# A change to a kernel

A Trainium2 kernel in Tile for eight cores. Each change is traced through the code before it is run; then its result is given, and at the end why.

## The inputs

From the reference program:

~~~python
D_MODEL = 1024
BATCH = 1
SEQ = 2048
DEPTH = 1
HEAD_DIM = 64
N_MIXERS = 4
GROUP_WIDTH = D_MODEL // N_MIXERS
N_GROUP_HEADS = GROUP_WIDTH // HEAD_DIM
MIX_WIDTH = N_MIXERS * GROUP_WIDTH
N_IN_SLICES = 13
IN_WIDTH = N_IN_SLICES * GROUP_WIDTH
DILATED_PAIRS = ((128, 1), (512, 4), (2048, 16))
ATT_BLOCK = 128
SGU_CHUNK = 128
POOL_SIZES = (2, 4, 8, 16)
POOL_CH = GROUP_WIDTH // len(POOL_SIZES)
RET_CHUNK = 128
NORM_EPS = 1e-6
kernel_name = "hymba_hybrid_dilated_sgu_pool_retention"
_drawn_inputs = setup_float32
def setup_float32(seed: int = 0) -> dict:
    key = jax.random.key(0)
    ks = jax.random.split(key, 12)
    f32 = jnp.float32
    nrm = lambda k, shape: jax.random.normal(k, shape, f32)
    return {
        "x": nrm(ks[0], (BATCH, SEQ, D_MODEL)),
        "pre_g": 1.0 + 0.05 * nrm(ks[1], (DEPTH, D_MODEL)),
        "w_in": nrm(ks[2], (DEPTH, D_MODEL, IN_WIDTH)) * D_MODEL ** -0.5,
        "sgu_g": 1.0 + 0.05 * nrm(ks[3], (DEPTH, GROUP_WIDTH)),
        "sgu_w": nrm(ks[4], (DEPTH, N_GROUP_HEADS, SGU_CHUNK, SGU_CHUNK)) * SGU_CHUNK ** -0.5,
        "sgu_b": 1.0 + 0.05 * nrm(ks[5], (DEPTH, N_GROUP_HEADS, SGU_CHUNK)),
        "pool_w": nrm(ks[6], (DEPTH, len(POOL_SIZES), POOL_CH, POOL_CH)) * POOL_CH ** -0.5,
        "pool_scale": 1.0 + 0.1 * nrm(ks[7], (DEPTH, GROUP_WIDTH)),
        "ret_g": 1.0 + 0.05 * nrm(ks[8], (DEPTH, GROUP_WIDTH)),
        "w_out": nrm(ks[9], (DEPTH, MIX_WIDTH, D_MODEL)) * MIX_WIDTH ** -0.5,
        "post_g": 1.0 + 0.05 * nrm(ks[10], (DEPTH, D_MODEL)),
    }
def setup_float32(seed=0):
    import zlib
    import numpy as np
    out = dict(_drawn_inputs(seed))
    spreads = {}
    factors = {}
    for name, (base, spread) in spreads.items():
        noise = np.random.default_rng([zlib.crc32(name.encode()), seed]).standard_normal(out[name].shape)
        drawn = base * np.exp(spread * noise) if base else spread * noise
        out[name] = __import__('jax').numpy.asarray(drawn.astype(out[name].dtype))
    for name, factor in factors.items():
        out[name] = (out[name] * factor).astype(out[name].dtype)
    return out
def setup_inputs():
    return {k: jnp.asarray(v).astype(jnp.bfloat16) for k, v in setup_float32(0).items()}
~~~

## The kernel

This version passes the check below. Parts that the changes do not touch are left out, as marked.

~~~python
from contextlib import ExitStack
import ml_dtypes
import numpy as np
import concourse.bass as bass
import concourse.tile as tile
from concourse import mybir
from concourse.masks import make_identity
from concourse.libnrt import PhysicalAddress, get_dma_mask_from_physical, logical_to_physical_core_id
ALL8 = ("core_a", "core_b", "hbm")
BF = mybir.dt.bfloat16
F32 = mybir.dt.float32
AF = mybir.ActivationFunctionType
OP = mybir.AluOpType
NEG = -1e30
EPS = 1e-6
SL = {n: i for i, n in enumerate(
    ("aq", "ak", "av", "ag", "bu", "bv", "bg", "cx", "cg", "dq", "dk", "dv", "dg"))}
# ... lines 18 to 44 left out
    for hf in range(2):
# ... lines 46 to 54 left out
def _percore():
    blocks, aug = [], []
    off = {}
    for c in range(8):
# ... lines 59 to 73 left out
        for name, u0 in (("1", -64), ("1z", 0)):
# ... lines 75 to 78 left out
            cols["cap" + name] = np.concatenate([m1[:, 0:128].T, m1[:, 128:256].T], 1)
# ... lines 80 to 84 left out
        for cc in range(c):
            co[cc] = g256 ** (c - 1 - cc)
# ... lines 87 to 107 left out
def kernel(tc: tile.TileContext, ins: dict, outs: list) -> None:
    nc = tc.nc
    groups = [list(range(8))]
    ctab, coff = _common()
    ptab, poff, atab = _percore()
    ctab_d = nc.inline_tensor(ctab, name="ctab")
    ptab_d = nc.inline_tensor(ptab, name="ptab")
    atab_d = nc.inline_tensor(atab, name="atab")
    g128 = np.exp(128 * np.log(1.0 - np.exp2(-5.0 - np.arange(4))))
    with ExitStack() as es:
        sb = es.enter_context(tc.sbuf_pool(name="sb", bufs=1))
        rot = es.enter_context(tc.sbuf_pool(name="rot", bufs=3))
# ... lines 120 to 127 stand in the diff
            return pmm.tile([128, 512], F32, tag="mm", name="mm")
        def sbank():
            return pss.tile([128, 512], F32, tag="s", name="s")
        idt = sb.tile([128, 128], BF, name="idt")
        make_identity(nc, idt[:])
        ident = idt[:]
# ... lines 134 to 137 left out
        wz = sb.tile([128, 512], BF, name="wz")
        nc.vector.memset(wz[:], 0.0)
        wps = sbank()
        def warm_up(n):
# ... lines 142 to 149 stand in the diff
        xin = ins["x"]
        load(out=xt[:, 0, :], in_=xin[0, 0:128, :])
# ... lines 152 to 161 stand in the diff
        pt = sb.tile([128, ptab.shape[2]], BF, name="pt")
        qx = sb.tile([128, 1024], BF, name="qx")
        kx = sb.tile([128, 2, 1024], BF, name="kx")
        at = atab_d[bass.ds(pid, 1), :, :].rearrange("o p f -> (o p) f")
# ... lines 166 to 168 left out
        ct = sb.tile([128, ctab.shape[1]], BF, name="ct")
        c1 = coff["zeta"][0] + coff["zeta"][1]
        load(out=ct[:, 0:c1], in_=ctab_d[:, 0:c1])
        sguw = sb.tile([128, 4, 128], BF, name="sguw")
        sgug = sb.tile([128, 256], BF, name="sgug")
        sgb = sb.tile([128, 2, 128], BF, name="sgb")
        plw = sb.tile([128, 2, 128], BF, name="plw")
# ... lines 176 to 186 stand in the diff
            load(out=sgug[:], in_=ins["sgu_g"][0, :].partition_broadcast(128))
            for g in range(4):
# ... lines 189 to 199 stand in the diff
        def Pc(k):
            o, w = poff[k]
            return pt[:, o:o + w]
        def rstd_of(dst, ms, n):
            nc.gpsimd.tensor_tensor(out=dst, in0=ms, in1=mhalf[:, 0:n], op=OP.pow)
# ... lines 205 to 214 left out
        xT = sb.tile([128, 8, 256], BF, name="xT")
        vec = sb.tile([128, 12], F32, name="vec")
        def squares(t):
            ja = rot.tile([128, 512], BF, tag="jk", name="jk")
            tc.keep_in_program_order(
                nc.scalar.activation(out=ja[:], in_=xt[:, t, 0:512], func=AF.Square, scale=1.0 / 32,
                                     accum_out=ss[:, t, 0:1]))
            jd = rot.tile([128, 512], BF, tag="pg", name="pg")
            tc.keep_in_program_order(
                nc.vector.tensor_tensor_reduce(out=jd[:], in0=xt[:, t, 512:1024], in1=xt[:, t, 512:1024],
                                               scale=1.0 / 1024, scalar=EPS, op0=OP.mult, op1=OP.add,
                                               accum_out=ss[:, t, 1:2]))
        def transposes(t):
            tps = []
            for pool, tag, k0, k1 in ((pmm, "mm", 0, 5), (pss, "s", 5, 8)):
                tp = pool.tile([128, 1024], BF, tag=tag, name="tp")
                for k in range(k0, k1):
                    tr(tp[:, (k - k0) * 128:(k - k0 + 1) * 128], xt[:, t, k * 128:(k + 1) * 128], ident)
                tps.append(tp)
            return tps
        def scale_x(t, tps):
            tc.keep_in_program_order(
                nc.vector.tensor_tensor(out=xg[:, 0:5, t * 128:(t + 1) * 128],
                                        in0=tps[0][:, 0:640].rearrange("p (k f) -> p k f", k=5),
                                        in1=vec[:, 0:5].unsqueeze(2).to_broadcast([128, 5, 128]), op=OP.mult))
            for k in range(5, 8):
                tc.keep_in_program_order(
                    nc.scalar.activation(out=xg[:, k, t * 128:(t + 1) * 128],
                                         in_=tps[1][:, (k - 5) * 128:(k - 4) * 128],
                                         func=AF.Copy, scale=vec[:, k:k + 1]))
        squares(0)
        vps = pmm.tile([128, 1024], BF, tag="mm", name="vps")
        tr(vps[:, 0:8], vec8[:], ident[0:8, 0:8])
        tc.keep_in_program_order(nc.scalar.activation(out=vec[:, 0:8], in_=vps[:, 0:8], func=AF.Copy))
# ... lines 249 to 254 left out
        nc.vector.tensor_tensor(out=ms[:], in0=ss[:, :, 0], in1=ss[:, :, 1], op=OP.add)
        rstd_of(rs[:], ms[:], 2)
        nc.vector.tensor_copy(out=rhl[:, 0, :], in_=rs[:])
        nc.vector.tensor_tensor(out=rhl[:, 1, :], in0=rs[:], in1=rhl[:, 0, :], op=OP.subtract)
        vaug = sb.tile([128, 46, 128], BF, name="vaug")
# ... lines 260 to 262 left out
        def rms_row():
            ps = sbank()
            for t in range(2):
                for i in range(2):
                    mm(ps[:, t * 128:(t + 1) * 128], lhsT=rhl[:, i, t:t + 1].to_broadcast([128, 128]), rhs=ident,
                       start=i == 0, stop=i == 1)
            nc.scalar.activation(out=RB[:], in_=ps[:, 0:256], func=AF.Copy)
        def lay_out(n, emit):
            banks = []
            for c2, ps in enumerate((bank(), sbank())):
                for k in range(8):
                    mm(ps[:, 0:256], lhsT=W[n][:, k, c2 * 128:(c2 + 1) * 128], rhs=xg[:, k, :],
                       start=k == 0, stop=k == 7)
                banks.append(ps)
            if n == "aq":
                rms_row()
            for c2, ps in enumerate(banks):
                emit(c2, [[x[64 * hp:64 * hp + 64, 0:256].rearrange("p (u b) -> p b u", b=2) for x in (ps, RB)]
                          for hp in range(2)])
        def emit_q(c2, srcs):
            for hp, (src, rb) in enumerate(srcs):
                h = 2 * c2 + hp
                nc.vector.scalar_tensor_tensor(out=sq[:, 2 * h:2 * h + 2, :], in0=src, scalar=0.125, in1=rb,
                                               op0=OP.mult, op1=OP.mult)
        def emit_kv(dt):
            def emit(c2, srcs):
                for hp, (src, rb) in enumerate(srcs):
                    nc.vector.tensor_tensor(out=dt[:, 2 * (2 * c2 + hp), :, :], in0=src, in1=rb, op=OP.mult)
                d = dt[:, 4 * c2:4 * c2 + 4, :, :].rearrange("p (h b) o u -> p h b o u", h=2)
                for o in range(2):
                    nc.scalar.activation(out=d[:, :, 1, o, :], in_=d[:, :, 0, 1 - o, :], func=AF.Copy)
# ... lines 294 to 296 left out
        rbx = RB[:].unsqueeze(1)
        def norm_x(e, k0, k1):
            tc.keep_in_program_order(e.tensor_tensor(out=xT[:, k0:k1, :], in0=xg[:, k0:k1, :],
                                                     in1=rbx.to_broadcast([128, k1 - k0, 256]), op=OP.mult))
        norm_x(nc.gpsimd, 0, 2)
        norm_x(nc.gpsimd, 2, 4)
        lay_out("ak", emit_kv(sk))
# ... lines 304 to 310 stand in the diff
                                                   rearrange="R p S f -> S p (R f)")]
            for i, (d, src) in enumerate(((kd, sk), (vd, sv))):
                incs.append(cc.remote_dma_broadcast_einops(d, src[:], remote_sem=cc.sems[1 + i],
                                                           rearrange="R p S o u -> S p o R u"))
# ... lines 315 to 321 stand in the diff
        yT = tile_of("yT", [128, 8, 256])
        def proj_ch(n):
            ps = bank()
            for c2 in range(2):
                for k in range(8):
                    mm(ps[:, c2 * 256:(c2 + 1) * 256], lhsT=W[n][:, k, c2 * 128:(c2 + 1) * 128],
                       rhs=xT[:, k, :], start=k == 0, stop=k == 7)
                    yield 131
            T["ps"] = ps
        def proj_tok(n):
            ps = bank()
            for t in range(2):
                for k in range(8):
                    mm(ps[:, t * 256:(t + 1) * 256], lhsT=xT[:, k, t * 128:(t + 1) * 128],
# ... lines 336 to 344 stand in the diff
                                 func=AF.Copy)
        def dk_tok():
            tp = pmm.tile([128, 1024], BF, tag="mm", name="tp")
            for t in range(2):
                for c2 in range(2):
                    tr(tp[:, t * 256 + c2 * 128:t * 256 + c2 * 128 + 128], T["dkT"][:, c2, t * 128:(t + 1) * 128], ident)
                    yield 66
            nc.vector.tensor_tensor(out=tile_of("dkz", [128, 2, 256])[:],
                                    in0=tp[:, 0:512].rearrange("p (t c) -> p t c", t=2),
                                    in1=C("zeta").unsqueeze(1).to_broadcast([128, 2, 256]), op=OP.mult)
        def states():
            kvp = bank()
            for t in range(2):
                for h in range(4):
                    for q in (0, 64):
                        mm(kvp[q:q + 64, t * 256 + h * 64:t * 256 + h * 64 + 64],
                           lhsT=T["dkz"][:, t, h * 64:(h + 1) * 64], rhs=T["dv"][:, t, h * 64:(h + 1) * 64],
                           start=True, stop=True)
                        yield 33
            kv0 = tile_of("kv0", [128, 256], F32)
            nc.scalar.activation(out=kv0[:], in_=kvp[:, 0:256], func=AF.Copy)
            Ssend = sb.tile([64, 256], BF, name="Ssend")
            for h in range(4):
                hs = slice(h * 64, (h + 1) * 64)
                nc.vector.scalar_tensor_tensor(out=Ssend[:, hs], in0=kv0[0:64, hs], scalar=float(g128[h]),
                                               in1=kvp[0:64, 256 + h * 64:256 + (h + 1) * 64],
                                               op0=OP.mult, op1=OP.add)
            Sall, halo = tile_of("Sall", [64, 8, 256]), tile_of("halo", [128, 256])
            with tc.collective(replica_groups=groups, shared_outs=[Sall[:], halo[:]], sems=2) as cc:
                inc2 = cc.remote_dma_broadcast_einops(halo[:], T["cx"][112:128, 1, :], remote_sem=cc.sems[1],
                                                      repeat="R p f -> S (R p) f")
                inc = cc.remote_dma_broadcast_einops(Sall[:], Ssend[:], remote_sem=cc.sems[0],
# ... lines 377 to 384 stand in the diff
        def inner():
            dqx = tile_of("dqx", [128, 2, 256])
            nc.gpsimd.tensor_tensor(
                out=dqx[:].rearrange("p c (t i) -> p c t i", t=2),
                in0=T["dqT"][:].rearrange("p c (t i) -> p c t i", t=2),
                in1=C("xi").rearrange("p (c i) -> p c i", c=2).unsqueeze(2).to_broadcast([128, 2, 2, 128]), op=OP.mult)
            innT = tile_of("innT", [128, 2, 2, 256])
            for hp in range(2):
                q = hp * 64
                ps = bank()
                for t in range(2):
                    for h2 in range(2):
                        mm(ps[:, t * 256 + h2 * 128:t * 256 + h2 * 128 + 128],
                           lhsT=T["dkT"][q:q + 64, h2, t * 128:(t + 1) * 128],
                           rhs=T["dqT"][q:q + 64, h2, t * 128:(t + 1) * 128], start=True, stop=True)
                        yield 66
                nc.vector.tensor_tensor(
                    out=innT[:, hp, :, :], in0=ps[:].rearrange("p (t f) -> p t f", t=2),
                    in1=C("decay")[:, hp * 256:(hp + 1) * 256].unsqueeze(1).to_broadcast([128, 2, 256]), op=OP.mult)
        def bv_part():
            yield from proj_tok("bv")
            ps = T["ps"]
            bvn = sb.tile([128, 2, 256], BF, name="bvn")
            st6 = sb.tile([128, 2, 6], F32, name="st6")
            mv = sb.tile([128, 2, 2], F32, name="mv")
            vare = sb.tile([128, 2], F32, name="vare")
            brs = sb.tile([128, 2], F32, name="brs")
            for t in range(2):
                nc.vector.bn_stats(out=st6[:, t, :], in_=ps[:, t * 256:(t + 1) * 256])
                nc.vector.bn_aggr(out=mv[:, t, :], in_=st6[:, t, :])
            nc.vector.tensor_scalar(out=vare[:], in0=mv[:, :, 1], scalar1=EPS, scalar2=None, op0=OP.add)
            rstd_of(brs[:], vare[:], 2)
            for t in range(2):
                nc.vector.tensor_scalar(out=bvn[:, t, :], in0=ps[:, t * 256:(t + 1) * 256], scalar1=mv[:, t, 0:1],
# ... lines 419 to 425 stand in the diff
                yield 66
# ... lines 427 to 448 stand in the diff
                q = (g % 2) * 64
                for t in range(2):
                    o = (g // 2) * 256 + t * 128
                    cs = slice(g * 64, (g + 1) * 64)
                    main = (Pc("bm0") if t == 0 else C("bm"))[:, g * 128:(g + 1) * 128]
                    mm(pl[q:q + 64, o:o + 128], lhsT=cx[:, t, cs], rhs=main, start=True, stop=False)
                    yield 66
                    prevt, tab = (halo[:, cs], Pc("bh")) if t == 0 else (cx[:, 0, cs], C("boff"))
# ... lines 457 to 473 stand in the diff
                yield 131
            prev = tile_of("prev", [128, 2, 256])
            nc.scalar.activation(out=prev[:, 0, :], in_=prevp[:, 0:256], func=AF.Copy)
            for h in range(4):
                hs = slice(h * 64, (h + 1) * 64)
# ... lines 479 to 485 stand in the diff
            for hp in range(2):
                q = hp * 64
                for t in range(2):
                    for h2 in range(2):
                        h = 2 * h2 + hp
                        mm(of_ap(t, h), lhsT=T["innT"][:, hp, t, h2 * 128:(h2 + 1) * 128],
                           rhs=T["dv"][:, t, h * 64:(h + 1) * 64], start=True, stop=False)
                        yield 33
# ... lines 494 to 537 stand in the diff
            for g0 in range(0, 46, 16):
                m = min(16, 46 - g0)
                tp = pmm.tile([128, 1024], BF, tag="mm", name="tp")
                for i in range(m):
                    tr(tp[:, i * 64:(i + 1) * 64], vsrc[g0 + i], ident[0:64, 0:64])
# ... lines 543 to 582 stand in the diff
        def keys1(kt, kb, o):
            return kt[:, o, 64 * kb:64 * kb + 128]
        def keys2(kt, n, r):
            return kt[:, 0, 256 * n + r:256 * n + 256:2]
        def keys3(kt, r):
            return kt[:, 0, r:1024:8]
        mx = sb.tile([128, 24], F32, name="mx")
        def rowmax(src, mask, col, w, rows=slice(0, 128)):
# ... lines 591 to 594 left out
            nc.vector.tensor_tensor_reduce(out=so_, in0=src, in1=mask, scale=1.0, scalar=-3e38,
                                           op0=OP.add, op1=OP.max, accum_out=mx[rows, col:col + 1])
        fill(2600)
        s0 = pot.tile([128, 1024], F32, tag="OT", name="s0")
        def pass1_br1(j):
            s = s0[:, 256 * j:256 * j + 256] if j < 4 else T["s"][:, 256 * (j % 2):256 * (j % 2) + 256]
            sj = s.rearrange("p (o u) -> p o u", o=2)
            for hf in range(2):
                u0 = 128 * j + 64 * hf - 64
                o = 64 if u0 < 0 else 0
                mm(sj[64 * hf:64 * hf + 64, :, o:128], lhsT=qa[:, 128 * j + 64 * hf:128 * j + 64 * hf + 64],
                   rhs=ka[:, :, u0 + o:u0 + 128], start=True, stop=True)
            return j, sj
        def rowmax_br1(j, sj):
            mk = Pc("msk1").rearrange("p (o u) -> p o u", o=2)
            if j == 0:
                rowmax(sj[0:64, :, 64:128], mk[0:64, :, 64:128], j, 128, slice(0, 64))
                rowmax(sj[64:128], mk[64:128], j, 256, slice(64, 128))
            else:
                rowmax(sj, mk, j, 256)
        for js in (range(0, 4), (4, 5), (6, 7)):
            if js[0]:
                T["s"] = sbank()
            for x in [pass1_br1(j) for j in js]:
                rowmax_br1(*x)
            fill(300)
        for n in range(4):
            s = sbank()
            o = 0 if n > 0 else 128
            for r in range(2):
                kk = ka[:, 0, max(256 * n - 256, 0) + r:256 * n + 256:2]
                mm(s[:, r * 256 + o:r * 256 + 256], lhsT=qa[:, 256 * n + r:256 * n + 256:2], rhs=kk,
# ... lines 627 to 629 left out
            fill(650)
        for r4 in range(2):
            s = sbank()
            rs4 = range(4 * r4, 4 * r4 + 4)
            for r in rs4:
                c0 = (r % 4) * 128
                mm(s[:, c0:c0 + 128], lhsT=qa[:, r:1024:8], rhs=keys3(ka, r), start=True, stop=True)
# ... lines 637 to 639 left out
            fill(800)
        nmx = sb.tile([128, 24], BF, name="nmx")
        nc.vector.tensor_scalar(out=nmx[:], in0=mx[:], scalar1=-1.0, scalar2=None, op0=OP.mult)
        fill(900)
        OT = pot.tile([128, 2, 8, 64], F32, tag="OT", name="OT")
        mrow = sb.tile([128, 2, 8, 64], F32, name="mrow")
        den = sb.tile([128, 2, 512], BF, name="den")
        rcol = sb.tile([128, 2, 4], F32, name="rcol")
# ... lines 648 to 654 stand in the diff
        def bank3():
            return sbank()[:].rearrange("p (j x) -> p j x", x=64)
        def maxima(hf):
# ... lines 658 to 660 left out
            for j in range(8):
                mm(R[0:65, j, :], lhsT=bcol(j), rhs=ident[:, h0:h1], start=True, stop=True)
            nc.scalar.activation(out=mr, in_=R[64:65], func=AF.Copy)
            R = bank3()
            for n in range(4):
                for r in range(2):
                    mm(R[0:65, 2 * n:2 * n + 2, r:64:2], lhsT=bcol(8 + 2 * n + r),
                       rhs=ident.rearrange("p (a x) -> p a x", a=2)[:, :, 32 * hf:32 * hf + 32],
                       start=True, stop=True)
            nc.vector.tensor_tensor(out=mr, in0=R[64:65], in1=mr, op=OP.min)
            R = bank3()
            for r in range(8):
                mm(R[0:65, :, r:64:8], lhsT=bcol(16 + r),
                   rhs=ident.rearrange("p (a x) -> p a x", a=8)[:, :, 8 * hf:8 * hf + 8], start=True, stop=True)
            nc.vector.tensor_tensor(out=qx[64:65, :].rearrange("p (j x) -> p j x", x=128)[:, :, h0:h1],
                                    in0=R[64:65], in1=mr, op=OP.min)
# ... lines 677 to 694 left out
        def probs(cap, cap0, tiles):
            s = sbank()
            w = cap.shape[1]
            z = cap0 is not None
            if z:
                mm(s[:, 0:w], lhsT=ident, rhs=cap0, start=True, stop=False, skip_group_check=True)
            mm(s[:, z * w:512].rearrange("p (a b) -> p a b", b=w), lhsT=ident,
               rhs=cap.unsqueeze(1).to_broadcast([128, 512 // w - z, w]), start=not z, stop=False,
               skip_group_check=True)
            last = max(i for i, x in enumerate(tiles) if x)
            for i, x in enumerate(tiles):
                if x:
                    mm(like(s[:, i * 64:(i + 1) * 64], x[1]), lhsT=x[0], rhs=x[1], start=False, stop=i == last,
                       skip_group_check=True)
# ... lines 709 to 712 left out
        def weigh(hf, pT, tiles):
            for i, x in enumerate(tiles):
                if x:
                    mm(x[3], lhsT=vaug[:, x[2], :], rhs=like(pT[:, i * 64:(i + 1) * 64], x[3]),
                       start=hf not in begun, stop=False, skip_group_check=True)
                    begun.add(hf)
        def den_cols(hf):
            O = OT[:, hf]
            nc.scalar.activation(out=den[64:128, hf, :], in_=O[64:128].rearrange("p j x -> p (j x)"), func=AF.Copy)
            fill(700)
            cols = sbank()
            for i in range(4):
                mm(cols[:, i:i + 1], lhsT=den[64:128, hf, i * 128:(i + 1) * 128], rhs=one1[64:128, :],
# ... lines 726 to 728 left out
        def den_rows(hf):
            O = OT[:, hf]
            rb = sbank()
            for i in range(4):
                mm(rb[0:64, i * 128:(i + 1) * 128], lhsT=rcb[:, hf, i:i + 1].to_broadcast([128, 64]),
                   rhs=ident, start=True, stop=True)
# ... lines 735 to 754 stand in the diff
        fill(900)
        todo = [(hf, g) for hf in range(2) for g in groups_of(hf)]
        waiting = []
        for i, (hf, g) in enumerate(todo):
            waiting.append((hf, probs(*g), g[2]))
            if len(waiting) > 1:
                fill(200)
                weigh(*waiting.pop(0))
# ... lines 763 to 766 left out
        fill(400)
        weigh(*waiting.pop(0))
        fill(300)
        den_cols(1)
        fill(600)
        den_rows(1)
        fill(1e9)
# ... lines 774 to 779 left out
        HALF = (slice(0, 512), slice(512, 1024))
        def send_home(cc, t):
            for arm in tc.SwitchCoreId([mybir.EngineType.Pool, mybir.EngineType.SP], n=512):
# ... lines 783 to 785 left out
                if rank:
                    for h, cs in enumerate(HALF):
                        cc.remote_dma(every[:, t, rank, cs], fin[t][:, cs],
                                      remote_sem=cc.sems[4 * t + 2 * h + (rank >= 4)],
# ... lines 790 to 792 left out
                if t == 0:
                    cc.wait_entry_barrier(synchronizes=[every[:]])
                nc.sync.dma_start(out=ov[t][:, 0, :], in_=fin[t][:])
                for h, cs in enumerate(HALF):
                    for ranks in (range(1, 4), range(4, 8)):
                        total = 0
                        for r in ranks:
                            src = logical_to_physical_core_id(arm.logical + r, arm.node_id_4, trn_type="TRN2")
                            total += get_dma_mask_from_physical(src, home).bit_count()
# ... lines 802 to 812 stand in the diff
                nc.scalar.activation(out=jk[:], in_=pso[c2][:], func=AF.Square, scale=1.0 / 32,
                                     accum_out=fss[:, t, c2:c2 + 1])
            nc.vector.tensor_scalar(out=fms[:, t:t + 1], in0=fss[:, t, 0:1], scalar1=fss[:, t, 1:2], scalar2=EPS,
                                    op0=OP.add, op1=OP.add)
            rstd_of(frs[:, t:t + 1], fms[:, t:t + 1], 1)
            y1 = rot.tile([128, 512], BF, tag="jk", name="jk")
            nc.scalar.activation(out=y1[:], in_=pso[1][:], func=AF.Copy, scale=frs[:, t:t + 1])
            pg = rot.tile([128, 512], BF, tag="pg", name="pg")
            nc.vector.scalar_tensor_tensor(out=pg[:], in0=pso[0][:], scalar=frs[:, t:t + 1],
                                           in1=postg[:, 0:512], op0=OP.mult, op1=OP.mult)
            nc.vector.tensor_tensor(out=fin[t][:, 0:512], in0=pg[:], in1=xt[:, t, 0:512], op=OP.add)
            pg = rot.tile([128, 512], BF, tag="pg", name="pg")
# ... lines 825 to 834 stand in the diff
~~~

## The check

Each version is built for the chip and then run in the instruction-level simulator with its race detector on. The run must end, and the outputs must be finite and agree with the reference within bounds. A version can fail by a data race, a semaphore race, a deadlock, NaN or inf, wrong values, a read of memory that it has not written, or a refusal by the build. The simulator fills memory that was never written with NaN and refuses most reads of bytes that still belong to an earlier tile. Tile gives a tile its slot at its first write; tiles of one tag take their slots in the order in which the code first writes them, while other ready work may be reordered; a deadlock over slots is found when the kernel is built. The race detector takes semaphore waits and drains, with what follows from them, as order. Queue order serves between TensorE's matmuls and transposes, except in the row-tile case below; on another engine it does not order a compute instruction's write after an earlier compute instruction's read, whatever the distance. It also counts as data races, when nothing orders them, two engines on one PSUM bank and 32-partition quadrant, reads included; two matmuls from different row tiles of one tiling mode into one bank and quadrant; and two Pool instructions in which different Q7 cores both read or both write the same 16 partitions, the cores being counted from each operand's start partition. A wait on an engine's compute instruction covers its earlier compute instructions. Most reads of SBUF or PSUM bytes last written under another tensor's name are refused, padding included.

## Change 1, to the kernel above

~~~diff
--- before.py
+++ after.py
@@ -120,8 +120,9 @@
         pmm = es.enter_context(tc.psum_pool(name="pmm", bufs=3))
         pss = es.enter_context(tc.psum_pool(name="pss", bufs=3))
         pot = es.enter_context(tc.psum_pool(name="pot", bufs=1))
+        T = {}
         def mm(*args, **kw):
-            tc.keep_in_program_order(nc.tensor.matmul(*args, **kw))
+            T["mm"] = tc.keep_in_program_order(nc.tensor.matmul(*args, **kw)).ins
         def tr(*args):
             tc.keep_in_program_order(nc.tensor.transpose(*args))
         def bank():
@@ -142,8 +143,11 @@
             for _ in range(n):
                 mm(wps[:], lhsT=wz[:, 0:128], rhs=wz[:], start=True, stop=True)
         warm_up(5)
-        def load(**kw):
-            tc.keep_in_program_order(nc.sync.dma_start(**kw))
+        def load(after=False, **kw):
+            d = tc.keep_in_program_order(nc.sync.dma_start(**kw))
+            if after:
+                tc.add_manual_dep(d.ins, T["mm"].name, mybir.DependencyInfo(
+                    mybir.DependencyClass.Sync, mybir.DependencyReason.DATA), reason="load after")
         xt = sb.tile([128, 2, 1024], BF, name="xt")
         vec8 = sb.tile([8, 128], BF, name="vec8")
         vec4 = sb.tile([4, 128], BF, name="vec4")
@@ -152,10 +156,10 @@
         load(out=vec8[:], in_=ins["pre_g"][0, :].rearrange("(k p) -> k p", p=128))
         load(out=xt[:, 1, :], in_=xin[0, 128:256, :])
         W = {}
-        wbuf = [sb.tile([128, 8, 256], BF, name=f"w{i}") for i in range(4)]
-        def load_w(n, i):
+        wbuf = [sb.tile([128, 8, 256], BF, name=f"w{i}") for i in range(9)]
+        def load_w(n, i, after=False):
             W[n] = wbuf[i]
-            load(out=W[n][:],
+            load(after=after, out=W[n][:],
                  in_=ins["w_in"][0, :, SL[n] * 256:(SL[n] + 1) * 256].rearrange("(k p) c -> p k c", p=128))
         for i, n in enumerate(("aq", "ak", "av", "dk")):
             load_w(n, i)
@@ -176,11 +180,7 @@
         postg = sb.tile([128, 1024], BF, name="postg")
         wo = [sb.tile([128, 2, 1024], BF, name=f"wo{k}") for k in range(4)]
         nc.vector.memset(plw[:], 0.0)
-        def later_loads():
-            load_w("dv", 0)
-            load_w("cx", 2)
-            load(out=ct[:, c1:], in_=ctab_d[:, c1:])
-            load_w("dq", 1)
+        def small_loads():
             load(out=vec4[0:2, :], in_=ins["pool_scale"][0, :].rearrange("(k p) -> k p", p=128))
             load(out=vec4[2:4, :], in_=ins["ret_g"][0, :].rearrange("(k p) -> k p", p=128))
             load(out=sguw[:], in_=ins["sgu_w"][0].rearrange("g t s -> t g s"))
@@ -189,11 +189,9 @@
                 q = (g % 2) * 64
                 load(out=sgb[q:q + 64, g // 2, :], in_=ins["sgu_b"][0, g, :].partition_broadcast(64))
                 load(out=plw[q:q + 64, g // 2, q:q + 64], in_=ins["pool_w"][0, g])
-        def load_wo():
-            for k in range(4):
-                load(out=wo[k][:],
-                     in_=ins["w_out"][0, k * 256:(k + 1) * 256, :].rearrange("(k p) c -> p k c", p=128))
-            load(out=postg[:], in_=ins["post_g"][0, :].partition_broadcast(128))
+        def load_wo(k):
+            load(after=True, out=wo[k][:],
+                 in_=ins["w_out"][0, k * 256:(k + 1) * 256, :].rearrange("(k p) c -> p k c", p=128))
         def C(k):
             o, w = coff[k]
             return ct[:, o:o + w]
@@ -304,7 +302,8 @@
         norm_x(nc.vector, 4, 6)
         norm_x(nc.vector, 6, 8)
         lay_out("av", emit_kv(sv))
-        later_loads()
+        load_w("dv", 0)
+        load_w("cx", 2)
         kd, vd = (d.rearrange("p o (r u) -> p o r u", r=8) for d in (kx[0:64, :, :], rv[:, :, :]))
         with tc.collective(replica_groups=groups, shared_outs=[qx[0:64, :], kx[0:64, :, :], rv[:]], sems=3) as cc:
             incs = [cc.remote_dma_broadcast_einops(qx[0:64, :], sq[:], remote_sem=cc.sems[0],
@@ -315,7 +314,6 @@
             for i, d in enumerate((qx[0:64, :], kx[0:64, :, :], rv[:])):
                 cc.wait_inc(cc.sems[i], incs[i], acquire=[d], expected_ns=1500)
         tc.keep_in_program_order(nc.gpsimd.memset(vaug[:, :, 64:128], 1.0))
-        T = {}
         def tile_of(name, shape, dt=BF):
             T[name] = sb.tile(shape, dt, name=name)
             return T[name]
@@ -336,9 +334,22 @@
                        rhs=W[n][:, k, :], start=k == 0, stop=k == 7)
                     yield 131
             T["ps"] = ps
-        def gate(n):
-            yield from proj_ch(n)
-            nc.scalar.activation(out=tile_of("s" + n, [128, 512])[:], in_=T["ps"][:], func=AF.Silu)
+        def proj_t(n, t):
+            ps = bank()
+            for c2 in range(2):
+                for k in range(8):
+                    mm(ps[:, c2 * 128:(c2 + 1) * 128], lhsT=W[n][:, k, c2 * 128:(c2 + 1) * 128],
+                       rhs=xT[:, k, t * 128:(t + 1) * 128], start=k == 0, stop=k == 7)
+                    yield 66
+            T["ps"] = ps
+        def gate(n, t):
+            yield from proj_t(n, t)
+            nc.scalar.activation(out=tile_of(f"s{n}{t}", [128, 256])[:], in_=T["ps"][:, 0:256], func=AF.Silu)
+        def gate_att(t):
+            yield from proj_t("ag", t)
+            sag = tile_of(f"sag{t}", [64, 2, 256])
+            for a in range(2):
+                nc.scalar.activation(out=sag[:, a, :], in_=T["ps"][64 * a:64 * a + 64, 0:256], func=AF.Silu)
         def copy_of(n, name, proj):
             yield from proj(n)
             nc.scalar.activation(out=tile_of(name, [128, 2, 256])[:].rearrange("p a b -> p (a b)"), in_=T["ps"][:],
@@ -377,8 +388,9 @@
                                                      repeat="R p f -> S p R f")
                 cc.wait_inc(cc.sems[1], inc2, acquire=[halo[:]], expected_ns=1500)
                 cc.wait_inc(cc.sems[0], inc, acquire=[Sall[:]], expected_ns=1500)
-            Sc = tile_of("Sc", [64, 8, 256])
-            nc.gpsimd.tensor_tensor(
+        def scale_states():
+            Sall, Sc = T["Sall"], tile_of("Sc", [64, 8, 256])
+            nc.vector.tensor_tensor(
                 out=Sc[:].rearrange("p r (h e) -> p (r h) e", h=4),
                 in0=Sall[:].rearrange("p r (h e) -> p (r h) e", h=4),
                 in1=Pc("coef")[0:64, :].unsqueeze(2).to_broadcast([64, 32, 64]), op=OP.mult)
@@ -419,7 +431,7 @@
                                         scalar2=brs[:, t:t + 1], op0=OP.subtract, op1=OP.mult)
             nc.gpsimd.tensor_tensor(out=tile_of("bvg", [128, 2, 256])[:], in0=bvn[:],
                                     in1=sgug[:].unsqueeze(1).to_broadcast([128, 2, 256]), op=OP.mult)
-        def bu_part():
+        def sgu_w():
             tp = pmm.tile([128, 1024], BF, tag="mm", name="tp")
             for g in range(4):
                 tr(tp[:, g * 128:(g + 1) * 128], sguw[:, g, :], ident)
@@ -427,22 +439,25 @@
             nc.vector.tensor_tensor(out=tile_of("swT", [128, 4, 128])[:],
                                     in0=tp[:, 0:512].rearrange("p (g t) -> p g t", g=4),
                                     in1=C("triu").unsqueeze(1).to_broadcast([128, 4, 128]), op=OP.mult)
-            yield from proj_ch("bu")
-            nc.vector.tensor_tensor(out=tile_of("ub", [128, 512])[:], in0=T["ps"][:], in1=T["sbg"][:], op=OP.mult)
-        def sgu_mix():
+        def bu_part(t):
+            yield from proj_t("bu", t)
+            nc.vector.tensor_tensor(out=tile_of(f"ub{t}", [128, 256])[:], in0=T["ps"][:, 0:256],
+                                    in1=T[f"sbg{t}"][:], op=OP.mult)
+        def tok(t):
+            return slice(t * 128, (t + 1) * 128)
+        def sgu_mix(t):
             mix = bank()
-            mm(mix[:].rearrange("p (c t f) -> p c t f", c=2, t=2), lhsT=ident,
-               rhs=sgb[:].unsqueeze(2).to_broadcast([128, 2, 2, 128]), start=True, stop=False, skip_group_check=True)
-            yield 263
+            mm(mix[:, 0:256].rearrange("p (c f) -> p c f", c=2), lhsT=ident, rhs=sgb[:], start=True, stop=False,
+               skip_group_check=True)
+            yield 131
             for g in range(4):
                 q = (g % 2) * 64
-                for t in range(2):
-                    o = (g // 2) * 256 + t * 128
-                    mm(mix[q:q + 64, o:o + 128], lhsT=T["bvg"][:, t, g * 64:(g + 1) * 64], rhs=T["swT"][:, g, :],
-                       start=False, stop=g == 3 and t == 1, skip_group_check=True)
-                    yield 66
-            nc.vector.tensor_tensor(out=yT[:, 2:4, :].rearrange("p a b -> p (a b)"), in0=mix[:], in1=T["ub"][:],
-                                    op=OP.mult)
+                o = (g // 2) * 128
+                mm(mix[q:q + 64, o:o + 128], lhsT=T["bvg"][:, t, g * 64:(g + 1) * 64], rhs=T["swT"][:, g, :],
+                   start=False, stop=g == 3, skip_group_check=True)
+                yield 66
+            nc.vector.tensor_tensor(out=yT[:, 2:4, tok(t)], in0=mix[:, 0:256].rearrange("p (c f) -> p c f", c=2),
+                                    in1=T[f"ub{t}"][:].rearrange("p (c f) -> p c f", c=2), op=OP.mult)
         def pooling():
             pl, cx, halo = bank(), T["cx"], T["halo"]
             for g in range(4):
@@ -457,17 +472,19 @@
                     mm(pl[q:q + 64, o:o + 16], lhsT=prevt, rhs=tab[:, g * 16:(g + 1) * 16], start=False, stop=True)
                     yield 25
             nc.scalar.activation(out=tile_of("plT", [128, 512])[:], in_=pl[:], func=AF.Copy)
-        def pool_out():
+        def pool_out(t):
             py = bank()
             for c2 in range(2):
-                mm(py[:, c2 * 256:(c2 + 1) * 256], lhsT=plw[:, c2, :], rhs=T["plT"][:, c2 * 256:(c2 + 1) * 256],
-                   start=True, stop=True)
-                yield 131
+                mm(py[:, c2 * 128:(c2 + 1) * 128], lhsT=plw[:, c2, :],
+                   rhs=T["plT"][:, c2 * 256 + t * 128:c2 * 256 + t * 128 + 128], start=True, stop=True)
+                yield 66
             for c2 in range(2):
-                nc.vector.scalar_tensor_tensor(out=yT[:, 4 + c2, :], in0=py[:, c2 * 256:(c2 + 1) * 256],
-                                               scalar=vec[:, 8 + c2:9 + c2], in1=T["scg"][:, c2 * 256:(c2 + 1) * 256],
+                nc.vector.scalar_tensor_tensor(out=yT[:, 4 + c2, tok(t)], in0=py[:, c2 * 128:(c2 + 1) * 128],
+                                               scalar=vec[:, 8 + c2:9 + c2],
+                                               in1=T[f"scg{t}"][:, c2 * 128:(c2 + 1) * 128],
                                                op0=OP.mult, op1=OP.mult)
         def cross_state():
+            scale_states()
             prevp = bank()
             for r in range(8):
                 mm(prevp[:, 0:256], lhsT=C("ident2")[0:64, :], rhs=T["Sc"][:, r, :], start=r == 0, stop=r == 7)
@@ -479,7 +496,7 @@
                 nc.vector.scalar_tensor_tensor(out=prev[:, 1, hs], in0=prevp[:, hs], scalar=float(g128[h]),
                                                in1=T["kv0"][:, hs], op0=OP.mult, op1=OP.add)
         def retain():
-            ofs = [sbank(), sbank()]
+            ofs = [bank(), bank()]
             def of_ap(t, h):
                 o = t * 128 + (h // 2) * 64
                 return ofs[h % 2][:, o:o + 64]
@@ -494,44 +511,41 @@
                         mm(of_ap(t, h), lhsT=T["dqx"][q:q + 64, h2, t * 128:(t + 1) * 128],
                            rhs=T["prev"][q:q + 64, t, h * 64:(h + 1) * 64], start=False, stop=True)
                         yield 33
+            of = tile_of("of", [128, 8, 64], F32)
+            for hp in range(2):
+                nc.scalar.activation(out=of[:, hp:8:2, :], in_=ofs[hp][:, 0:256].rearrange("p (i e) -> p i e", e=64),
+                                     func=AF.Copy)
             rst = sb.tile([128, 8, 6], F32, name="rst")
             rmv = sb.tile([128, 8, 2], F32, name="rmv")
             rva = sb.tile([128, 8], F32, name="rva")
             rrs = sb.tile([128, 8], F32, name="rrs")
-            rnb = sb.tile([128, 8], F32, name="rnb")
-            on = tile_of("on", [128, 512])
             for i in range(8):
-                nc.vector.bn_stats(out=rst[:, i, :], in_=of_ap(i // 4, i % 4))
+                nc.vector.bn_stats(out=rst[:, i, :], in_=of[:, i, :])
                 nc.vector.bn_aggr(out=rmv[:, i, :], in_=rst[:, i, :])
             nc.vector.tensor_scalar(out=rva[:], in0=rmv[:, :, 1], scalar1=EPS, scalar2=None, op0=OP.add)
             rstd_of(rrs[:], rva[:], 8)
-            nc.vector.scalar_tensor_tensor(out=rnb[:], in0=rmv[:, :, 0], scalar=-1.0, in1=rrs[:],
-                                           op0=OP.mult, op1=OP.mult)
-            for i in range(8):
-                if i % 2 == 0:
-                    nc.vector.tensor_scalar(out=on[:, i * 64:(i + 1) * 64], in0=of_ap(i // 4, i % 4),
-                                            scalar1=rmv[:, i, 0:1], scalar2=rrs[:, i:i + 1],
-                                            op0=OP.subtract, op1=OP.mult)
-                else:
-                    nc.scalar.activation(out=on[:, i * 64:(i + 1) * 64], in_=of_ap(i // 4, i % 4), func=AF.Identity,
-                                         bias=rnb[:, i:i + 1], scale=rrs[:, i:i + 1])
-        def ret_out():
+            on = tile_of("on", [128, 8, 64])
+            nc.vector.tensor_tensor(out=of[:], in0=of[:], in1=rmv[:, :, 0].unsqueeze(2).to_broadcast([128, 8, 64]),
+                                    op=OP.subtract)
+            nc.vector.tensor_tensor(out=on[:], in0=of[:], in1=rrs[:].unsqueeze(2).to_broadcast([128, 8, 64]),
+                                    op=OP.mult)
+        def ret_out(t):
             tp = pmm.tile([128, 1024], BF, tag="mm", name="tp")
-            for t in range(2):
-                for c2 in range(2):
-                    tr(tp[:, c2 * 256 + t * 128:c2 * 256 + t * 128 + 128],
-                       T["on"][:, t * 256 + c2 * 128:t * 256 + c2 * 128 + 128], ident)
-                    yield 66
+            on = T["on"][:].rearrange("p i e -> p (i e)")
             for c2 in range(2):
-                nc.vector.scalar_tensor_tensor(out=yT[:, 6 + c2, :], in0=tp[:, c2 * 256:(c2 + 1) * 256],
+                tr(tp[:, c2 * 128:c2 * 128 + 128], on[:, t * 256 + c2 * 128:t * 256 + c2 * 128 + 128], ident)
+                yield 66
+            for c2 in range(2):
+                nc.vector.scalar_tensor_tensor(out=yT[:, 6 + c2, tok(t)], in0=tp[:, c2 * 128:(c2 + 1) * 128],
                                                scalar=vec[:, 10 + c2:11 + c2],
-                                               in1=T["sdg"][:, c2 * 256:(c2 + 1) * 256], op0=OP.mult, op1=OP.mult)
+                                               in1=T[f"sdg{t}"][:, c2 * 128:(c2 + 1) * 128], op0=OP.mult, op1=OP.mult)
         def late_vecs():
             vps = pmm.tile([128, 1024], BF, tag="mm", name="vps")
             tr(vps[:, 0:4], vec4[:], ident[0:4, 0:4])
             yield 60
             nc.scalar.activation(out=vec[:, 8:12], in_=vps[:, 0:4], func=AF.Copy)
         def v_tiles():
+            tp = None
             vsrc = [keys2(rv, n, r) for n in range(4) for r in range(2)]
             vsrc += [keys3(rv, r) for r in range(8)]
             vsrc += [keys1(rv, kb, o) for kb in range(15) for o in range(2)]
@@ -543,40 +557,58 @@
                     yield 33
                 nc.scalar.activation(out=vaug[:, g0:g0 + m, 0:64],
                                      in_=tp[:, 0:64 * m].rearrange("p (i d) -> p i d", d=64), func=AF.Copy)
+        def mixed(a, b):
+            for x in a:
+                yield x
+                y = next(b, None)
+                if y is not None:
+                    yield y
         def pieces():
             yield from copy_of("dk", "dkT", proj_ch)
+            load(after=True, out=ct[:, c1:], in_=ctab_d[:, c1:])
             load_w("bv", 3)
             yield from copy_of("dv", "dv", proj_tok)
-            load_w("dg", 0)
+            load_w("dq", 1, after=True)
+            small_loads()
             yield from dk_tok()
-            yield from v_tiles()
             yield from copy_of("cx", "cx", proj_tok)
-            load_w("cg", 2)
-            load_wo()
+            load_w("ag", 4, after=True)
             yield from states()
-            yield from copy_of("dq", "dqT", proj_ch)
-            load_w("bg", 1)
-            yield from bv_part()
-            load_w("bu", 3)
+            vt = v_tiles()
+            yield from mixed(bv_part(), vt)
+            load_w("dg", 5, after=True)
+            yield from mixed(copy_of("dq", "dqT", proj_ch), vt)
+            load_w("cg", 6, after=True)
+            yield from vt
+            yield from sgu_w()
+            yield from late_vecs()
             yield from inner()
-            yield from late_vecs()
+            load_w("bg", 7, after=True)
             yield from cross_state()
-            yield from gate("dg")
-            load_w("ag", 0)
+            load_w("bu", 8, after=True)
+            yield from pooling()
+            load_wo(0)
+            load_wo(3)
             yield from retain()
-            yield from gate("cg")
-            yield from pooling()
-            yield from gate("bg")
-            yield from bu_part()
-            yield from ret_out()
-            yield from pool_out()
-            yield from gate("ag")
-            yield from sgu_mix()
+            load_wo(2)
+            load_wo(1)
+            load(out=postg[:], in_=ins["post_g"][0, :].partition_broadcast(128))
+            for t in range(2):
+                yield from gate_att(t)
+                yield from gate("dg", t)
+                yield from ret_out(t)
+                yield from gate("cg", t)
+                yield from pool_out(t)
+                yield from gate("bg", t)
+                yield from bu_part(t)
+                yield from sgu_mix(t)
+                yield None
         work = pieces()
         def fill(ns):
-            while ns > 0:
+            while ns > 0 and "stopped" not in T:
                 took = next(work, None)
                 if took is None:
+                    T["stopped"] = True
                     return
                 ns -= took
         qa, ka = qx[0:69, :], kx[0:69, :, :]
@@ -648,7 +680,7 @@
         rcb = sb.tile([128, 2, 4], BF, name="rcb")
         rec = sb.tile([64, 2, 512], F32, name="rec")
         so = [sb.tile([64, 8, 64], BF, name=f"so{hf}") for hf in range(2)]
-        ro = [sb.tile([128, 8, 64], BF, name=f"ro{hf}") for hf in range(2)]
+        ro = [sb.tile([64, 8, 64], BF, name=f"ro{hf}") for hf in range(2)]
         qb = qa.rearrange("p (j x) -> p j x", x=128)
         def bcol(c):
             return nmx[:, c:c + 1].to_broadcast([128, 65])
@@ -735,20 +767,17 @@
             nc.scalar.activation(out=rec[:, hf, :], in_=rb[0:64, :], func=AF.Copy)
             nc.vector.tensor_tensor(out=so[hf][:].rearrange("p j x -> p (j x)"),
                                     in0=O[0:64].rearrange("p j x -> p (j x)"), in1=rec[:, hf, :], op=OP.mult)
-            with tc.collective(replica_groups=groups, shared_outs=[ro[hf][0:64, :, :]], sems=1) as cc:
-                inc = cc.remote_dma_broadcast_einops(ro[hf][0:64, :, :], so[hf][:], remote_sem=cc.sems[0],
+            with tc.collective(replica_groups=groups, shared_outs=[ro[hf][:]], sems=1) as cc:
+                inc = cc.remote_dma_broadcast_einops(ro[hf][:], so[hf][:], remote_sem=cc.sems[0],
                                                      rearrange="R p S u -> S p R u")
-                cc.wait_inc(cc.sems[0], inc, acquire=[ro[hf][0:64, :, :]], expected_ns=1500)
+                cc.wait_inc(cc.sems[0], inc, acquire=[ro[hf][:]], expected_ns=1500)
         def att_gate(hf):
             rov = ro[hf][:].rearrange("p (c a b) u -> p c a b u", c=2, a=2)
-            nc.scalar.activation(out=rov[64:128, :, 0, :, :].rearrange("p c b u -> p c (b u)"),
-                                 in_=rov[0:64, :, 1, :, :].rearrange("p c b u -> p c (b u)"), func=AF.Copy)
-            for c2 in range(2):
+            sag = T[f"sag{hf}"][:].rearrange("p a (c u b) -> p a c b u", c=2, b=2)
+            for a in range(2):
                 nc.vector.tensor_tensor(
-                    out=yT[:, c2, 128 * hf:128 * hf + 128].rearrange("p (u b) -> p b u", b=2),
-                    in0=rov[:, c2, 0, :, :],
-                    in1=T["sag"][:, c2 * 256 + 128 * hf:c2 * 256 + 128 * hf + 128].rearrange("p (u b) -> p b u", b=2),
-                    op=OP.mult)
+                    out=yT[64 * a:64 * a + 64, 0:2, tok(hf)].rearrange("p c (u b) -> p c b u", b=2),
+                    in0=rov[:, :, a], in1=sag[:, a], op=OP.mult)
         maxima(0)
         fill(700)
         maxima(1)
@@ -802,11 +831,11 @@
                         part = every[:, t, ranks[0]:ranks[-1] + 1, cs]
                         cc.wait_inc(cc.sems[4 * t + 2 * h + (ranks[0] >= 4)], total, acquire=[part])
                         nc.sync.dma_start(out=ov[t][:, ranks[0]:ranks[-1] + 1, cs], in_=part)
-        def project(pso, t, ks):
+        def project(pso, t):
             for c2 in range(2):
-                for k in ks:
+                for k in (0, 1, 6, 7, 4, 5, 2, 3):
                     mm(pso[c2][:], lhsT=yT[:, k, t * 128:(t + 1) * 128],
-                       rhs=wo[k // 2][:, k % 2, c2 * 512:(c2 + 1) * 512], start=k == 2, stop=k == 1)
+                       rhs=wo[k // 2][:, k % 2, c2 * 512:(c2 + 1) * 512], start=k == 0, stop=k == 3)
         def finish_rows(cc, pso, t):
             for c2 in range(2):
                 jk = rot.tile([128, 512], BF, tag="jk", name="jk")
@@ -825,10 +854,11 @@
             nc.vector.tensor_tensor(out=pg[:], in0=y1[:], in1=postg[:, 512:1024], op=OP.mult)
             nc.vector.tensor_tensor(out=fin[t][:, 512:1024], in0=pg[:], in1=xt[:, t, 512:1024], op=OP.add)
             send_home(cc, t)
-        att_gate(0)
-        att_gate(1)
-        pso = [[bank(), bank()], [sbank(), sbank()]]
         with tc.collective(replica_groups=groups, shared_outs=[every[:]], sems=8) as cc:
             for t in range(2):
-                project(pso[t], t, (2, 3, 4, 5, 6, 7, 0, 1))
-                finish_rows(cc, pso[t], t)
+                att_gate(t)
+                pso = [sbank(), sbank()]
+                project(pso, t)
+                finish_rows(cc, pso, t)
+                T.pop("stopped", None)
+                fill(1e9)
~~~

### Trace

1. The hunks in order.
- `T = {}` moves up, and `mm` stores its last instruction in `T["mm"]`.
- `load` gains `after`, a Sync dependency on that matmul.
- `wbuf` grows from 4 to 9 buffers.
- The loads are split up: `small_loads`, `load_wo(k)`, and `dv`/`cx` loaded directly.
- `proj_t`, `gate`, `gate_att`: one row tile each, `[:, 0:256]` of a "mm" bank.
- `scale_states` moves from Pool to Vector and is called from `cross_state`.
- `sgu_w` is split from `bu_part`; `bu_part`, `sgu_mix`, `pool_out`, `ret_out` work per `t`.
- `retain` takes two "mm" banks and copies them to `of`.
- `v_tiles` is now interleaved by `mixed` with `bv_part` and `dq`.
- `pieces` is reordered and yields `None` per `t`; `fill` stops at it.
- `ro` shrinks to 64 partitions, and `att_gate` writes both partition halves.
- `project` has a new k order, and the tail alternates `t`.

2. `load(after=True)`. Does `T["mm"]` exist at the first such call? `warm_up(5)` and all of `lay_out` precede `pieces`, so it does. The DMA waits for a matmul traced before it, so the edge points backward and forms no cycle.

3. Weights. Old buffers are reused for dv (0), cx (2), bv (3) and dq (1). `load_w("bv", 3)` follows `dk`'s matmuls, and buffer 1 (ak) was read in `lay_out`. ag, dg, cg, bg and bu use 4 to 8, fresh. The growth is 5 × 8 × 256 × 2 = 20480 bytes per partition. The total cannot be formed, because many tile lines are left out.

4. `T["ps"]` under `mixed`. Can `v_tiles` overwrite it? `v_tiles` only sets its local `tp`. `proj_tok` sets `T["ps"]` after its last yield, and `bv_part` reads it in the same `next`. Closed.

5. "mm" slots (3) under `mixed`. The first writes run bv `ps`, `tp` group 0, dq `ps`, `tp` group 1. Group 1 needs bv's or group 0's slot. All of bv's readers are traced before dq's first matmul, so no slot cycle arises. `retain` holds two banks and frees them at the two `of` copies. The main code takes "s" banks. Closed.

6. `fill` and `None`. The final `fill(1e9)` ends at the `None` after t = 0. `T.pop("stopped", None)` then lets t = 1 run, which makes `sag1`, `sdg1`, `scg1`, `sbg1` before `att_gate(1)`. The last `fill` meets the exhausted generator and returns. Closed.

7. `att_gate`. For a = 1 the output starts at partition 64, while both inputs, `rov[:, :, a]` and `sag[:, a]`, start at 0. The Trainium skill (VectorE page) ties the hang to two SBUF inputs in different quadrants; here they share quadrant 0. Shapes are [64, 2, 2, 64] on all three: 256 = c·u·b = 2·64·2. `project` starts at k = 0 and stops at k = 3, the first and last of its tuple. Closed.

8. `vaug`. Readers: `mm(x[3], lhsT=vaug[:, x[2], :], ...)` in `weigh`. Writers: `memset(vaug[:, :, 64:128], 1.0)`, and for columns 0:64 only the copy `out=vaug[:, g0:g0 + m, 0:64]` in `v_tiles`. That copy runs at the `next` after a group's last transpose. Tile orders a read after writes already traced, so the trace position of each copy matters. Is each group traced before the `weigh` that needs it?

9. Old order: `v_tiles` came after dk, dv and dk_tok, so it ended at 2096 + 2096 + 264 + 46·33 = 5974 ns of work. The printed fills before `nmx` and just after it give 2600 + 900 + 2600 + 1600 + 900 = 8600. The old version had room.

10. New order: before `vt` lie dk, dv, dk_tok, cx and states, 2096·3 + 264 + 528 = 7080. Group 0's copy needs 16 pairs (131 + 33) and dq's first matmul more, 9835. Group 1's needs 32 pairs, 12328. Group 2's needs 14·33 more, 12790.

11. The fills by hand, with overshoot.
- `fill(2600)`: 20 × 131, so dk and 4 of dv.
- Three `fill(300)`: 3 matmuls each, dv at 13.
- First `fill(650)`: 3 dv (393) + dk_tok (264) = 657. The other three: 5 cx each, 15.
- First `fill(800)`: 131 + 528 + 131 + 33 = 823, one bv pair. Second: 5 pairs, 6 in all.
- `fill(900)`: 5 pairs and one matmul, so bv's matmul 12.
- `fill(700)` after `maxima(0)`: 33 + 4 pairs + dq's first matmul.
- `fill(900)` before `todo`: group 0's copy, one transpose, pairs 2 to 6, and dq's matmul 7.

12. The loop: at i = 0 nothing is weighed. At i = 1 to 4 each `fill(200)` runs 33 + 131 + 33 + 131 = 328, reaching dq's matmul 9, 11, 13, 15; items 0 to 3 are weighed. Only vaug 0..15 are written by then. At i = 5: 33 + 131 + 33, then `vt` goes on, so group 1's copy is traced before item 4. At i = 6: seven transposes. Six more, then group 2's copy, come before item 6.

13. Which indices do the items need? `vsrc` is 8 of `keys2`, 8 of `keys3`, then `keys1` for 15 kb × 2, at index 16 + 2·kb + o. A bank holds 512/64 = 8 tiles. The "cap1" table is two 128-column parts of `m1` transposed side by side; `pass1_br1` uses 64 query rows per half, so w = 128 and four j fit a bank. Half 0 has u0 = 128j − 64, so kb = 2j − 1, up to 13: indices to 43, two banks. Dilation 2 fills about two more banks and dilation 8 one, so half 0 is about items 0 to 4.

14. Can some order inside half 0 save it? Its second branch-1 bank (j = 4..7) has kb 7, 9, 11, 13, indices 30 to 43. Indices 32 and above belong to group 2, copied only before item 6. Items 0 to 4 all come earlier, and in `todo` half 0 precedes half 1. If branch 1 comes last, item 3 already reads 18..27 before group 1's copy. `groups_of` (within lines 677 to 694) and lines 763 to 766 are left out, so an unseen fill could alter the count; the printed ones fall short by several hundred ns.

15. Consequence: `weigh` for half 0 takes columns 0:64 of vaug tiles that nothing has written under that name. The pool has `bufs=1`, and only the ones columns were set. The copies traced later are merely ordered behind this read. The bytes are never-written SBUF, NaN-filled, and would go through TensorE into `OT` and `so`.

16. Weighing: the other places close or cannot be summed. The vaug read is fixed by trace order, hence the same on every schedule. Forecast: the version fails by reading never-written parts of `vaug` in half 0's `weigh`, with NaN as its visible trace. The remaining doubt is the left-out lines.

Verdict before the run: it reads memory that it has not written, or goes out of bounds (chance of passing: 14 in 100).

### Result

The version read memory that it had not written, or went out of bounds.

~~~text
concourse.bass_interp.WorkerFailure: Worker process crashed during simulation: 1 (exit code 1), 2 (exit code 1), 3 (exit code 1), 4 (exit code 1), 5 (exit code 1), 6 (exit code 1), 7 (exit code 1), 8 (exit code 1)
Worker 1 raised RuntimeError: Attempt to read data for sbuf tensor vaug_220 (id: 48) accessed memory that's partially uninitialized
(The other workers' errors are in this exception's `raised`, and on stderr.)
~~~

## Trying a fix

Steps 8 to 15 found this fault: `vaug_220` in the message is `vaug`, whose columns 0:64 `weigh` reads before `v_tiles` has traced their copies. A repair has to finish `v_tiles` before the first `weigh`; a drain before `todo` does so and keeps `mixed`.

~~~diff
--- before.py
+++ after.py
@@ -558,4 +558,5 @@
                 nc.scalar.activation(out=vaug[:, g0:g0 + m, 0:64],
                                      in_=tp[:, 0:64 * m].rearrange("p (i d) -> p i d", d=64), func=AF.Copy)
+            T["v_done"] = True
         def mixed(a, b):
             for x in a:
@@ -783,4 +784,6 @@
         maxima(1)
         fill(900)
+        while "v_done" not in T:
+            fill(1)
         todo = [(hf, g) for hf in range(2) for g in groups_of(hf)]
         waiting = []
~~~

`v_done` is set only after the third copy, so every `vaug` column is traced as written before any `weigh`, whatever the fills add up to. The loop ends, since `v_tiles` finishes before the first `None`. It adds no tile; the "mm" slots keep their order, and `probs` takes "s" banks. The remaining risk is a second fault of the reordered tail that the crash hid, in the collectives or in values. Chance of passing: 82 in 100.

The patched version passed the check.

The pass confirms that tracing all three copies before the first `weigh` removes the refusal; it does not test step 13's tile order, nor does the message say which `weigh` made the refused read. The words "has to finish `v_tiles` before the first `weigh`" above asked for too much: it is enough that each group's copy is traced before the first `weigh` that reads that group. The patched version was not run on a chip. The patch cures the fault: the values are now written before they are read, whatever the budgets. It gives up having the rest of `v_tiles`, and the `dq` matmuls mixed with it, among the `weigh` calls. `mixed` and the new piece order stay.

## Why change 1 failed

The rule comes from how Tile traces: a read is ordered behind writes traced before it, so a copy traced later cannot serve an earlier `weigh`. Before the change only the budgets protected these lines: `v_tiles` came straight after `dk_tok`, and its end fell within the fills ahead of the loop. A chip would be harmed too: the matmul would take whatever SBUF held as attention values.

The trace in hindsight. The forecast named the right fault and buffer. Steps 8 to 12 decided it: the copies' trace positions, counted against the fills. Step 11's count holds: the second `fill(800)` takes 5·164 = 820, so bv stands at 6 pairs, and `fill(900)` takes 5·164 + 131 = 951, which ends on bv's matmul 12. Step 16's words "with NaN as its visible trace" were wrong, as was step 15's expectation that the NaN-filled bytes would reach `OT` and `so`: the simulator refused the read itself, and the message reports no NaN. Steps 13 and 14 rested on left-out lines for `groups_of` and tile order. The failing run and the pass of the patched version together answer step 8's question with no.

To carry over. When a generator's pieces are reordered and advanced by time budgets, recount the budgets to check that each producer is traced before its first consumer, or is drained explicitly before it.
